# A change to a kernel

A Trainium2 kernel in raw Bass. Each change is traced through the code before it is run; then its result is given, and at the end why.

## The inputs

From the reference program:

~~~python
D_MODEL = 1024
BATCH = 1
SEQ = 512
DEPTH = 1
GDN_HEADS = 8
GDN_HEAD_DIM = 128
GDN_WIDTH = GDN_HEADS * GDN_HEAD_DIM
GDN_CHUNK = 64
CONV_K = 5
DIL_GROUPS = ((128, 1), (512, 4), (2048, 16))
DIL_N_GROUPS = 3
DIL_HEADS_PER_GROUP = 4
DIL_HEADS = DIL_N_GROUPS * DIL_HEADS_PER_GROUP
DIL_HEAD_DIM = 128
DIL_WIDTH = DIL_HEADS * DIL_HEAD_DIM
DIL_OUT_WIDTH = DIL_HEADS_PER_GROUP * DIL_HEAD_DIM
DIL_BLOCK = 64
REL_BUCKETS = 32
REL_MAX_DIST = 1024
D_FF = 4 * D_MODEL
EPS = 1e-6
NEG = -1e30
C_QA = 0
C_KA = C_QA + GDN_WIDTH
C_VA = C_KA + GDN_WIDTH
C_ZA = C_VA + GDN_WIDTH
C_AF = C_ZA + GDN_WIDTH
C_AB = C_AF + GDN_HEADS
C_BF = C_AB + GDN_HEADS
C_BB = C_BF + GDN_HEADS
C_QB = C_BB + GDN_HEADS
C_KB = C_QB + DIL_WIDTH
C_VB = C_KB + DIL_WIDTH
C_GA = C_VB + DIL_WIDTH
C_GB = C_GA + D_MODEL
IN_COLS = C_GB + D_MODEL
GRID_W = 64
HEAD_DIM = 64
RWKV_HEADS = 8
RWKV_WIDTH = RWKV_HEADS * HEAD_DIM
DECAY_RANK = 64
ICLR_RANK = 64
GATE_RANK = 128
NA_HEADS = 8
N_GROUPS = 4
def setup_inputs(seed=0):
    out = dict(first_inputs(seed))
    for name, value in second_inputs(seed + 1).items():
        if name != "x":
            out[name + "_2"] = value
    return out
def setup_inputs(seed=0):
    import zlib
    import numpy as np
    out = dict(_drawn_inputs(seed))
    spreads = {}
    factors = {'norm1_g_2': 5.305,
     'w_up_f_2': 3.574,
     'w_up_b_2': 3.596,
     'k_a_2': 2.777,
     'lnx_g_2': 64.0,
     'lnx_b_2': 64.0,
     'q_gain_2': 25.886,
     'k_gain_2': 27.119,
     'rpb_2': 31.662,
     'b_gate_2': 25.955,
     'norm2_g_2': 11.932,
     'b_router_group_2': 64.0,
     'b_router_expert_2': 28.2,
     'k_k_2': 7.341}
    for name, (base, spread) in spreads.items():
        noise = np.random.default_rng([zlib.crc32(name.encode()), seed]).standard_normal(out[name].shape)
        drawn = base * np.exp(spread * noise) if base else spread * noise
        out[name] = __import__('jax').numpy.asarray(drawn.astype(out[name].dtype))
    for name, factor in factors.items():
        out[name] = (out[name] * factor).astype(out[name].dtype)
    return out
~~~

## The kernel

This version passes the check below. Parts that the changes do not touch are left out, as marked.

~~~python
import math
from contextlib import ExitStack, contextmanager
from collections import namedtuple
import numpy as np
import concourse.bass as bass
from concourse import mybir
F32 = mybir.dt.float32
F32R = mybir.dt.float32r
ALU = mybir.AluOpType
ACT = mybir.ActivationFunctionType
AX = mybir.AxisListType.X
U32 = mybir.dt.uint32
ds = bass.ds
P = 128
T = 512
NT = T // P
D = 1024
KT = D // P
# ... lines 19 to 31 left out
RW = 512
R_LORA = 3 * RW
N_Q, N_K, N_V = 1920, 2432, 2944
N_GA, N_GB = 3456, 4480
# ... lines 36 to 98 left out
def bcast_rows(row, n, width, parts=P):
# ... lines 100 to 123 left out
        self.used.append(self.nc.alloc_semaphore(name=f"{self.name}_{name}"))
        return self.used[-1]
    def sems(self, name, n):
        return [self.sem(f"{name}{i}") for i in range(n)]
    def sb(self, name, shape, dt=F32):
        return self.ctx.enter_context(self.nc.sbuf_tensor(f"{self.name}_{name}", shape, dt))
    def banks(self, n=8):
        return [self.ctx.enter_context(self.nc.psum_tensor(f"{self.name}_bank{i}", [P, 512], F32)) for i in range(n)]
    def block(self):
        return self.ctx.enter_context(self.nc.Block())
# ... lines 134 to 140 left out
def norm_phase(nc, G, name, gain, first=None, gains=None, parts=None, early=()):
# ... lines 142 to 148 left out
        bank = ph.banks()
        block = ph.block()
        done = 1 if gains is not None else 0
# ... lines 152 to 241 left out
        def _(pe):
            if first is not None:
                pe.wait_ge(s.const_in, 16)
            for t in range(NT):
                pe.wait_ge(s.h_ready, t + 1)
                turn_rows(pe, bank[2 * t:2 * t + 2], h[:, t, :], G.c("ident"), s.turned)
# ... lines 248 to 258 left out
        w_in_sem = ph.sems("w_in", 2)
        hh = ph.sb("hh", [P, KT, T], F32R)
        hl = ph.sb("hl", [P, KT, T], F32R)
# ... lines 262 to 264 left out
        bias = ph.sb("bias", [P, DHG, LINES, P])
# ... lines 266 to 271 left out
        bank = ph.banks()
        block = ph.block()
        LW = LINE + 1
        obT = G.obT[:].rearrange("p h (l s) -> p h l s", s=SIG)
# ... lines 276 to 281 left out
        cols = [(C_QB, C_KB)[m % 2] + (m // 2) * DHG * P if m < 6 else C_VB + (m - 6) * DHG * P for m in range(W9)]
        order = (0, 1, 6, 2, 3, 4, 7, 5, 8)
# ... lines 284 to 519 left out
def products(pe, bank, left, right, pairs, start=True, stop=True):
    for n, (l, r) in enumerate(pairs):
        pe.matmul(bank, left(0, l), right(0, r), start=(start and n == 0), stop=False)
        pe.matmul(bank, left(0, l), right(1, r), start=False, stop=False)
        ins = pe.matmul(bank, left(1, l), right(0, r), start=False, stop=(stop and n == len(pairs) - 1))
    return ins
# ... lines 526 to 528 left out
    xr = G.X[:].rearrange("p a b -> p (a b)")
    return xr[:, 0:256].rearrange("p (k c) -> p k c", k=KT), [xr[:, a:a + D].rearrange("p (k c) -> p k c", k=KT) for a in (2 * D, 3 * D)]
def gdn_phase(nc, G, w_in, dt_row, alog_row, convw, norm_col, hh, hl, gc_dram, nt_dram, inv_dram, early, gate_cols, gates_dram, logits_back):
    with Phase(nc, "gdn", "small h_h h_l ab abs_ sc1 sc2 sc3 gd cum cums expd gt turned gts gc_out gcb hi lo proj conv sq vs zs "
# ... lines 533 to 560 left out
        gst = ph.sb("gst", [P, T])
# ... lines 562 to 567 left out
        bank = ph.banks()
        block = ph.block()
        xr, yr, hr = (a.rearrange("p a b -> p (a b)") for a in (G.X[:], G.Y[:], G.hT[:]))
# ... lines 571 to 578 left out
        units = 2 * KT - 2
        nblocks = 4 * GH + units
# ... lines 581 to 585 left out
        cols = (None, C_KA, C_QA, C_VA, C_ZA)
# ... lines 587 to 605 left out
        def emptied(r):
            g, b = place_of(r)
            if b == 0:
                return s.gs, unit_of(r) + 1
            return (s.zs, g + 1) if b == 4 else (s.conv, 3 * g + b)
# ... lines 611 to 633 left out
            def store(u):
                sp.wait_ge(s.gs, u + 1)
                sp.dma_start(gates_dram[u // 2, :, u % 2, :], gst[:]).then_inc(s.gate_out, 16)
# ... lines 637 to 708 left out
            def lower(r):
                if r < nblocks:
                    pool.wait_ge(s.hi, r + 1)
                    pool.tensor_tensor(ws[:, r % 2, 1], raw[r], ws[:, r % 2, 0], ALU.subtract).then_inc(s.lo, 1)
# ... lines 713 to 976 left out
            def higher(r):
                if r < nblocks:
                    act.wait_ge(w_ready[r % 2], 16 * (r // 2) + 16)
                    if r >= 2:
                        act.wait_ge(s.proj, r - 1)
                    act.activation(ws[:, r % 2, 0], raw[r], ACT.Copy).then_inc(s.hi, 1)
# ... lines 983 to 993 left out
            def gate(u):
                r = block_of(u)
                act.wait_ge(s.proj, r + 1)
                if u:
                    act.wait_ge(s.gate_out, 16 * u)
                act.activation(gst[:], bank[r % 2][:, :], ACT.Copy).then_inc(s.gs, 1)
# ... lines 1000 to 1100 left out
        def _(dve):
# ... lines 1102 to 1215 left out
            for p in periods:
# ... lines 1217 to 1257 left out
                if i is not None:
                    take_yz(i, 2)
# ... lines 1260 to 1269 stand in the diff
        wbs = ph.sb("wbs", [P, 2, 2, kb, P], F32R)
# ... lines 1271 to 1276 stand in the diff
        hh, hl = parts
        xr = G.X[:].rearrange("p a b -> p (a b)")
        wb = xr[:, wb_room * D:wb_room * D + 2 * kb * P].rearrange("p (j k c) -> p j k c", j=2, k=kb)
        branch = [G.oaT[:, k, :] for k in range(ka)] + [G.obT[:, k, :] for k in range(kb)]
        @block.sync
        def _(sp):
# ... lines 1283 to 1293 left out
            def load_logits(q):
                if q < 2:
                    sp.sem_inc(sg_ready[q], 16)
                else:
                    sp.wait_ge(s.mixed, q - 1)
                    sp.dma_start(sg[:, q % 2], gates_dram[q]).then_inc(sg_ready[q % 2], 16)
            load_logits(0)
            load_logits(1)
# ... lines 1302 to 1307 stand in the diff
                if q < last:
                    load_logits(q)
            sp.wait_ge(s.b_l, KT)
# ... lines 1311 to 1352 left out
        def _(act):
            def high_a(q):
                act.wait_ge(a_ready[q % 2], 16 * (q // 2) + 16)
                if q >= 2:
                    act.wait_ge(s.a_mm, q - 1)
                act.activation(was[:, q % 2, 0], wa[q % 2], ACT.Copy).then_inc(s.a_h, 1)
            def high_b(q):
                act.wait_ge(b_ready[q % 2], 16 * (q // 2) + 16)
                if q >= 2:
                    act.wait_ge(s.b_mm, q - 1)
                act.activation(wbs[:, q % 2, 0], wb[:, q % 2], ACT.Copy).then_inc(s.b_h, 1)
            def split(k):
                act.activation(oh[:, k, :], branch[k], ACT.Copy).then_inc(s.o_h, 1)
# ... lines 1366 to 1387 stand in the diff
            high_b(1)
            sigmoids(1)
# ... lines 1390 to 1394 left out
        def _(dve):
# ... lines 1396 to 1400 left out
            for q in range(KT):
                j = q % 2
                dve.wait_ge(s.sig, q + 1)
                for n, done in enumerate((s.a_mm, s.b_mm)):
                    if q == last:
# ... lines 1406 to 1597 stand in the diff
    with Phase(nc, name, "w_h w_l m_h m_l done bsq mean broot gain_in x_ready xsq xroot h_ready turned parted up_in up_h up_l "
               "rows_out route_in logits chain") as ph:
# ... lines 1600 to 1604 left out
        bank = ph.banks()
        block = ph.block()
# ... lines 1607 to 1740 left out
        def _(pool):
            for k in range(KT):
                pool.wait_ge(s.w_h, k + 1)
                pool.tensor_tensor(ws[:, k, 1], wr[:, out_room[k % 4], :], ws[:, k, 0], ALU.subtract).then_inc(s.w_l, 1)
            if first_up is not None:
                pool.wait_ge(s.up_h, 1)
                pool.tensor_tensor(ms[:, :, 1, 0:DE], first_up[0][:], ms[:, :, 0, 0:DE], ALU.subtract)
# ... lines 1748 to 1828 left out
        bank = ph.banks()
        block = ph.block()
# ... lines 1831 to 2021 left out
        bank = ph.banks(3)
        block = ph.block()
        @block.sync
        def _(sp):
            for q in range(2):
                load_experts(sp, weights, q, q)
# ... lines 2028 to 2042 left out
        def _(act):
            act.wait_ge(s.dif, 1)
            act.activation(w4[:, 1], w4[:, 1], ACT.Exp).then_inc(s.e1, 1)
            act.wait_ge(s.dif, 2)
            act.activation(c1[:, 6], c1[:, 6], ACT.Exp).then_inc(s.e2, 1)
# ... lines 2048 to 2145 left out
        wgu, wd, g_ready, u_ready, dn_ready = weights[3:]
        h_in, y_out = (ph.sems(n, 2) for n in ("h_in", "y_out"))
        bank = ph.banks()
        block = ph.block()
        hT, Y = G.hT[:].rearrange("p k t -> p (k t)"), G.Y[:].rearrange("p t d -> p (t d)")
# ... lines 2151 to 2155 left out
        order = [0, 1, 2] + [n for m in range(6) for n in (NEXP // 2 + m, 3 + 2 * m, 4 + 2 * m)]
# ... lines 2157 to 2191 left out
        def _(pool):
            for q in range(PAIRS):
                j = q % 2
                if q >= 2:
                    pool.wait_ge(s.turned, 2 * (q - 1))
                pool.indirect_dma_start(hg[:, j, :], None, rows_dram, bass.IndirectOffsetOnAxis(rows[:, pair_of[q]:pair_of[q] + 1], 0)
                                        ).then_inc(h_in[j], 16)
# ... lines 2199 to 2322 left out
        yg = ph.sb("yg", [P, 2 * NT, D])
        block = ph.block()
        @block.gpsimd
        def _(pool):
            for m in range(2 * NT):
                pool.indirect_dma_start(yg[:, m, :], None, y_dram, bass.IndirectOffsetOnAxis(place[:, m // 2, m % 2:m % 2 + 1], 0)
                                        ).then_inc(got[m], 16)
# ... lines 2330 to 2341 left out
        def _(sp):
            for t in range(NT):
                sp.wait_ge(s.sum, t + 1)
                sp.dma_start(out[0, t * P:(t + 1) * P, :], G.X[:, t, :]).then_inc(s.out, 16)
            sp.wait_ge(s.out, 16 * NT)
def grid_attention_phase(nc, G, w_in, rpb, gains, hh, hl, x_dram, early):
    PAIR, UNITS = 4, 8
    with Phase(nc, "na", "toep small hi lo proj copied sqd ssq lnd rn qk vtr vtok masked logits taken negmax expd "
# ... lines 2350 to 2354 left out
        bias = ph.sb("bias", [P, 8, 14, 64])
# ... lines 2356 to 2364 left out
        bank = ph.banks()
        block = ph.block()
# ... lines 2367 to 2369 left out
        cols = (N_Q, N_K, N_V)
# ... lines 2371 to 2400 left out
        def _(pool):
            for r in range(last):
                pool.wait_ge(s.hi, r + 1)
                pool.tensor_tensor(ws[:, r % 2, 1], wr[:, r % 2], ws[:, r % 2, 0], ALU.subtract).then_inc(s.lo, 1)
# ... lines 2405 to 2489 left out
            def higher(r):
                if r < last:
                    act.wait_ge(w_ready[r % 2], 16 * (r // 2) + 16)
                    if r >= 2:
                        act.wait_ge(s.proj, r - 1)
                    act.activation(ws[:, r % 2, 0], wr[:, r % 2], ACT.Copy).then_inc(s.hi, 1)
# ... lines 2496 to 2561 left out
        def _(dve):
# ... lines 2563 to 2614 left out
            for i in range(PAIR):
                for m in range(UNITS):
# ... lines 2617 to 2623 left out
                    if m == 3 and i + 1 < PAIR:
                        unit_q(i + 1)
# ... lines 2626 to 2636 stand in the diff
        mu = ph.sb("mu", [P, 4, 9])
# ... lines 2638 to 2654 left out
        vb = ph.sb("vb", [P, T])
# ... lines 2656 to 2661 left out
        blk = ph.sb("blk", [64, HB, HB])
# ... lines 2663 to 2669 stand in the diff
        GA = xr[:, 0:2048].rearrange("p (e d n c) -> p e d n c", e=2, d=2, n=NT)
        NN = xr[:, 2048:4096].rearrange("p (d e n c) -> p d e n c", d=2, e=2, n=NT)
# ... lines 2672 to 2680 left out
        AN, CT, BT, CN = range(4)
        A_, R_ = range(2)
        incl, strict = (G.c("le"), G.c("ge")), (G.c("lt"), G.c("gt"))
        wv = w_in.rearrange("(k p) c -> p k c", p=P)
        raw = [hr[:, q * D:q * D + D].rearrange("p (k c) -> p k c", k=KT) for q in range(2)]
        nt_rows = nt_dram.rearrange("(b r) (j i) -> b j r i", b=NBLK, j=HB)
# ... lines 2687 to 2695 stand in the diff
            return a.rearrange("p n c -> p (n c)")
        def wide(bank_):
            return bank_[:, :].rearrange("p (n c) -> p n c", n=NT)
        def hd(e):
            return slice(HR * e, HR * e + HR)
# ... lines 2701 to 2709 stand in the diff
            if q < LORA:
                return mul[:, q, t:t + 1]
            j = (q - LORA) % 3
            return mu[:, (q - LORA) // 3, 3 * j + t:3 * j + t + 1]
# ... lines 2714 to 2717 left out
        def _(sp):
            def load(q):
                if q < 2:
                    sp.sem_inc(s.w_in, 16)
                elif q < nblocks:
# ... lines 2723 to 2728 stand in the diff
            for dst, src in ((mul[:], A.mu_lora), (mu[:], A.mu_rkv), (par[:], A.rw_par), (a0[:], A.a0), (gup[:], A.g_up[0]),
# ... lines 2730 to 2744 stand in the diff
                        src = NN[c0].rearrange("p d e n c -> p (d e n) c")
                        sp.dma_start(nt_rows[(b % 2) * 4 + b // 2], src[:, :, c0]).then_inc(s.nt_out, 16)
# ... lines 2747 to 2759 left out
                    for b in range(NBLK):
# ... lines 2761 to 2774 stand in the diff
            def lower(q):
                if q < nblocks:
                    pool.wait_ge(s.hi, q + 1)
                    pool.tensor_tensor(ws[:, q % 2, 1], raw[q] if q < 2 else wr[:], ws[:, q % 2, 0], ALU.subtract).then_inc(s.lo, 1)
# ... lines 2779 to 2789 left out
            def solve(g):
# ... lines 2791 to 2803 left out
                pool.tensor_copy(XX[:, 1], X.rearrange("q i j -> q j i")).then_inc(s.sub, 1)
                c.clear()
            for q in range(6):
# ... lines 2807 to 2829 stand in the diff
                    pool.wait_ge(s.kd, g + 1)
# ... lines 2831 to 2842 left out
        def _(pe):
            todo = []
            def fill(n):
                for _ in range(n):
                    if not todo:
                        return
# ... lines 2849 to 2860 stand in the diff
                                   [(k, k)], start=(k == 0), stop=(k == KT - 1))
                    if k == KT - 1:
                        ins.then_inc(s.proj, 1)
# ... lines 2864 to 2926 left out
            def gram_n(g, m):
# ... lines 2928 to 2933 stand in the diff
                    pe.wait_ge(s.shift, LORA + 3 * g + 3)
# ... lines 2935 to 3037 left out
            for o in range(16):
                up(o)
# ... lines 3040 to 3050 stand in the diff
                    fill(5 if g is not None else 3)
# ... lines 3052 to 3134 left out
        def _(act):
            def higher(q):
                if q < nblocks:
                    act.wait_ge(s.w_in, 16 * q + 16)
                    if q >= 2:
# ... lines 3140 to 3150 stand in the diff
                if r % 2 == 0:
                    act.activation(ft[:, b, d, R_], bank[7][:, :], ACT.Exp)
                    act.activation(Kz[:, d], bank[7][:, :], ACT.Exp, scale=-1.0).then_inc(s.ex, 1)
# ... lines 3154 to 3160 left out
            def root(g):
# ... lines 3162 to 3164 left out
                act.activation(rn[:], rn[:], ACT.Exp, scale=-0.5).then_inc(s.rn, 1)
            def rates(g):
                act.wait_ge(s.af, 8)
# ... lines 3168 to 3180 stand in the diff
                act.activation(dst, src, ACT.Copy).then_inc(s.tok, 1)
            higher(0)
# ... lines 3183 to 3210 left out
            higher(7)
# ... lines 3212 to 3226 stand in the diff
                    rates(g)
# ... lines 3228 to 3247 stand in the diff
                    act.activation(ysb[:], bank[6][:, :], ACT.Copy).then_inc(s.yc, 1)
                if g is not None:
                    take(g, 0)
# ... lines 3251 to 3262 stand in the diff
                if i is not None:
                    act.wait_ge(s.var, i + 1)
                    act.activation(rn[:], bank[7][:, :], ACT.Ln, bias=G.eps[:, 1:2], scale=1.0 / HR).then_inc(s.rvl, 1)
# ... lines 3266 to 3275 left out
        def _(dve):
# ... lines 3277 to 3283 stand in the diff
                for e in range(2):
# ... lines 3285 to 3300 left out
            def unit(g):
                dve.wait_ge(s.rn, g + 1)
                c.link(dve.scalar_tensor_tensor(kk[:], rkv[:, 1, :], par[:, g, 0:1], rn[:], ALU.mult, ALU.mult))
# ... lines 3304 to 3497 left out
def build(nc, A, out):
# ... lines 3499 to 3501 left out
    nt_dram = nc.dram_tensor("diagonal_blocks", (64, HB * HB), F32, kind="Internal").ap()
    gates_dram = nc.dram_tensor("gate_logits", (KT, P, 2, T), F32, kind="Internal").ap()
    inv_dram = nc.dram_tensor("inverse_blocks", (4 * 32, HB * HB), F32, kind="Internal").ap()
    x_dram = nc.dram_tensor("residual_rows", (T, D), F32, kind="Internal").ap()
    ob_dram = nc.dram_tensor("branch_rows", (P, NT * T), F32, kind="Internal").ap()
# ... lines 3507 to 3509 left out
    with ExitStack() as ctx:
        G = Shared()
        G.const = ctx.enter_context(nc.sbuf_tensor("const", [P, NCONST], F32))
        G.X = ctx.enter_context(nc.sbuf_tensor("X", [P, NT, D], F32))
        G.hT = ctx.enter_context(nc.sbuf_tensor("hT", [P, KT, T], F32))
        G.c = lambda n, a=0, b=None: G.const[:, CC[n][0] + a:CC[n][0] + (CC[n][1] if b is None else b)]
        G.eps = ctx.enter_context(nc.sbuf_tensor("eps", [P, 4], F32))
        G.Y = ctx.enter_context(nc.sbuf_tensor("Y", [P, NT, D], F32))
        G.row_sums = ctx.enter_context(nc.sbuf_tensor("row_sums", [P, 6, NT], F32))
        G.mT = G.Y[:].rearrange("p t (a c) -> p (t a) c", a=2)
        room = G.Y[:].rearrange("p t d -> p (t d)")[:, 0:2048].rearrange("p (b k c) -> p b k c", b=2, k=KT)
# ... lines 3521 to 3527 stand in the diff
                   early=[(room[:, n], wi[:, :, c0:c0 + P], 0) for n, c0 in enumerate((C_QB, C_KB))])
        with nc.sbuf_tensor("obT1", [P, NT, T], F32) as G.obT:
# ... lines 3530 to 3532 left out
            with nc.sbuf_tensor("oaT1", [P, KT, T], F32) as G.oaT, nc.sbuf_tensor("hh1", [P, KT, T], F32R) as hh, \
                    nc.sbuf_tensor("hl1", [P, KT, T], F32R) as hl:
# ... lines 3535 to 3542 left out
        with nc.sbuf_tensor("split1", [P, KT, 2, T], F32R) as ms, nc.sbuf_tensor("hh3", [P, KT, T], F32R) as hh, \
                nc.sbuf_tensor("hl3", [P, KT, T], F32R) as hl, nc.sbuf_tensor("wu", [P, KT, DE], F32) as wu:
# ... lines 3545 to 3547 left out
        w_in2 = A.w_in_2[0]
        wi2 = w_in2.rearrange("(k p) c -> p k c", p=P)
        with branches(nc, G, 2):
            with nc.sbuf_tensor("hh2", [P, KT, T], F32R) as hh, nc.sbuf_tensor("hl2", [P, KT, T], F32R) as hl:
                norm_phase(nc, G, "n3", None, None, gains, (hh, hl),
                           [(room[:, n], wi2[:, :, c0:c0 + P], 0) for n, c0 in enumerate((N_Q, N_K))])
# ... lines 3554 to 3562 stand in the diff
                      router=(A.w_router, A.b_router, logits))
# ... lines 3564 to 3571 left out
            ready = [ex.sems(n, 6) for n in ("g_ready", "u_ready", "dn_ready")]
# ... lines 3573 to 3595 left out
~~~

## The check

Each version is built for the chip and then run in the instruction-level simulator with its race detector on. The run must end, and the outputs must be finite and agree with the reference within bounds. A version can fail by a data race, a semaphore race, a deadlock, NaN or inf, wrong values, a read of memory that it has not written, or a refusal by the build. The simulator fills memory that was never written with NaN and refuses most reads of bytes that still belong to an earlier tile.

## Change 1, to the kernel above

~~~diff
--- before.py
+++ after.py
@@ -1260,10 +1260,10 @@
                     chain(i)
                 convolve(10)
                 c.clear()
-def merge_from_logits(nc, G, name, w_a, w_b, gate_view, w_out, parts, gates_dram, wg, wa, sg, wb_room, out_room):
+def merge_from_logits(nc, G, name, w_a, w_b, gate_view, w_out, parts, gates_dram, wg, wa, sg, wb_room, out_room, gate_bias=None):
     ka, kb = w_a.shape[0] // P, w_b.shape[0] // P
     last = KT - 1
-    with Phase(nc, name, "o_h o_l gate_h first_l second_l gate_in a_h a_l b_h b_l gate_mm a_mm b_mm sig part mixed next_in") as ph:
+    with Phase(nc, name, "o_h o_l gate_h first_l second_l gate_in bias_in a_h a_l b_h b_l gate_mm a_mm b_mm sig part mixed next_in") as ph:
         s = ph.s
         a_ready, b_ready, sg_ready = (ph.sems(n, 2) for n in ("a_ready", "b_ready", "sg_ready"))
         was = ph.sb("was", [P, 2, 2, ka, P], F32R)
@@ -1271,6 +1271,7 @@
         wgs = ph.sb("wgs", [P, 2, 2, KT, P], F32R)
         oh = ph.sb("oh", [P, ka + kb, T], F32R)
         ol = ph.sb("ol", [P, ka + kb, T], F32R)
+        gb = ph.sb("gb", [P, KT, 2])
         bank = ph.banks()
         block = ph.block()
         va, vb = (w.rearrange("(k p) c -> p k c", p=P) for w in (w_a, w_b))
@@ -1302,6 +1303,8 @@
             sp.dma_start(wg[1], gate_view).then_inc(s.gate_in, 16)
             load_branches(0)
             load_branches(1)
+            if gate_bias is not None:
+                sp.dma_start(gb[:], gate_bias).then_inc(s.bias_in, 16)
             sp.dma_start(G.X[:, out_room[0], :], w_out[0:P, :]).then_inc(s.next_in, 16)
             for q in range(2, KT):
                 load_branches(q)
@@ -1366,22 +1369,30 @@
             def sigmoids(q):
                 if q < last:
                     act.wait_ge(sg_ready[q % 2], 16 * (q // 2) + 16)
-                    act.activation(sg[:, q % 2], sg[:, q % 2], ACT.Sigmoid).then_inc(s.sig, 1)
+                    if gate_bias is None:
+                        act.activation(sg[:, q % 2], sg[:, q % 2], ACT.Sigmoid).then_inc(s.sig, 1)
+                        return
+                    if q == 0:
+                        act.wait_ge(s.bias_in, 16)
+                    for n in range(2):
+                        ins = act.activation(sg[:, q % 2, n, :], sg[:, q % 2, n, :], ACT.Sigmoid, bias=gb[:, q, n:n + 1])
+                    ins.then_inc(s.sig, 1)
                     return
                 act.wait_ge(s.mixed, q - 1)
                 for n in range(2):
                     act.wait_ge(s.gate_mm, n + 1)
-                    act.activation(sg[:, q % 2, n, :], bank[6 + n][:, :], ACT.Sigmoid).then_inc(s.sig, 1)
+                    act.activation(sg[:, q % 2, n, :], bank[6 + n][:, :], ACT.Sigmoid,
+                                   bias=gb[:, q, n:n + 1] if gate_bias is not None else 0.0).then_inc(s.sig, 1)
             act.activation(wgs[:, 0, 0], wg[0], ACT.Copy).then_inc(s.gate_h, 1)
             high_a(0)
             split(0)
             split(1)
             act.wait_ge(s.gate_in, 16)
             act.activation(wgs[:, 1, 0], wg[1], ACT.Copy).then_inc(s.gate_h, 1)
-            for k in range(2, 6):
+            for k in range(2, ka - 2):
                 split(k)
             high_b(0)
-            for k in range(6, ka + kb):
+            for k in range(max(2, ka - 2), ka + kb):
                 split(k)
             sigmoids(0)
             high_a(1)
@@ -1406,192 +1417,6 @@
                         dve.wait_ge(s.sig, q + n + 1)
                     dve.wait_ge(done, q + 1)
                     dve.tensor_tensor(sg[:, j, n, :], sg[:, j, n, :], bank[2 * j + n][:, :], ALU.mult).then_inc(s.part, 1)
-                dve.wait_ge(s.part, 2 * q + 2)
-                dve.tensor_tensor(G.mT[:, q, :], sg[:, j, 0, :], sg[:, j, 1, :], ALU.add).then_inc(s.mixed, 1)
-def merge_phase(nc, G, name, w_a, w_b, wg_dram, cols, w_out, gate_bias, parts, gate_room, ready, rooms):
-    ka, kb = w_a.shape[0] // P, w_b.shape[0] // P
-    with Phase(nc, name, "o_h o_l gate_h gate_l a_h a_l b_h b_l gate_mm a_mm b_mm sig part mixed bias_in next_in") as ph:
-        s = ph.s
-        a_ready, b_ready, g_ready = (ph.sems(n, 2) for n in ("a_ready", "b_ready", "g_ready"))
-        was = ph.sb("was", [P, 2, ka, P], F32R)
-        wbs = ph.sb("wbs", [P, 2, kb, P], F32R)
-        wgs = ph.sb("wgs", [P, 3, 2, KT, P], F32R)
-        oh = ph.sb("oh", [P, ka + kb, T], F32R)
-        ol = ph.sb("ol", [P, ka + kb, T], F32R)
-        gb = ph.sb("gb", [P, KT, 2])
-        bank = ph.banks()
-        block = ph.block()
-        va, vb, vg = (w.rearrange("(k p) c -> p k c", p=P) for w in (w_a, w_b, wg_dram))
-        hh, hl = parts
-        sg_room, wb_room, out_room = rooms
-        xr, hr = (t[:].rearrange("p a b -> p (a b)") for t in (G.X, G.hT))
-        wg = [hr[:, a * D:a * D + D].rearrange("p (k c) -> p k c", k=KT) for a in gate_room]
-        wa = [hr[:, a * D:a * D + ka * P].rearrange("p (k c) -> p k c", k=ka) for a in range(4) if a not in gate_room]
-        wb = xr[:, wb_room * D:wb_room * D + 2 * kb * P].rearrange("p (j k c) -> p j k c", j=2, k=kb)
-        sg = xr[:, sg_room * D:(sg_room + 2) * D].rearrange("p (j n t) -> p j n t", j=2, n=2)
-        branch = [G.oaT[:, k, :] for k in range(ka)] + [G.obT[:, k, :] for k in range(kb)]
-        def unit(q, n):
-            return 2 * (q - ready) + n
-        @block.sync
-        def _(sp):
-            def load_gates(q):
-                for n in range(2):
-                    u = unit(q, n)
-                    if u < 2 and ready == 0:
-                        sp.sem_inc(g_ready[n], 16)
-                        continue
-                    if u >= 2:
-                        sp.wait_ge(s.gate_l, u - 1)
-                    sp.dma_start(wg[n], vg[:, :, cols[n] + q * P:cols[n] + (q + 1) * P]).then_inc(g_ready[n], 16)
-            def load_branches(q):
-                c0 = slice(q * P, (q + 1) * P)
-                if q == 0 and ready:
-                    sp.sem_inc(a_ready[0], 16)
-                else:
-                    if q >= 2:
-                        sp.wait_ge(s.a_l, q - 1)
-                        sp.wait_ge(s.b_l, q - 1)
-                    sp.dma_start(wa[q % 2], va[:, :, c0]).then_inc(a_ready[q % 2], 16)
-                sp.dma_start(wb[:, q % 2], vb[:, :, c0]).then_inc(b_ready[q % 2], 16)
-            for q in range(ready, 2):
-                load_gates(q)
-                if q == 0:
-                    load_branches(0)
-            if ready:
-                load_branches(0)
-            if gate_bias is not None:
-                sp.dma_start(gb[:], gate_bias).then_inc(s.bias_in, 16)
-            for q in range(KT):
-                if q + 2 < KT:
-                    load_gates(q + 2)
-                if q + 1 < KT:
-                    load_branches(q + 1)
-            for k in range(2):
-                if k:
-                    sp.wait_ge(s.b_l, KT)
-                sp.dma_start(G.X[:, out_room[k], :], w_out[k * P:(k + 1) * P, :]).then_inc(s.next_in, 16)
-            sp.wait_ge(s.next_in, 32)
-        @block.gpsimd
-        def _(pool):
-            def low_gate(q, n):
-                u = unit(q, n)
-                pool.wait_ge(s.gate_h, u + 1)
-                pool.tensor_tensor(wgs[:, u % 3, 1], wg[n], wgs[:, u % 3, 0], ALU.subtract).then_inc(s.gate_l, 1)
-            def low_branches(q):
-                pool.wait_ge(s.a_h, q + 1)
-                pool.tensor_tensor(was[:, 1], wa[q % 2], was[:, 0], ALU.subtract).then_inc(s.a_l, 1)
-                pool.wait_ge(s.b_h, q + 1)
-                pool.tensor_tensor(wbs[:, 1], wb[:, q % 2], wbs[:, 0], ALU.subtract).then_inc(s.b_l, 1)
-            if ready == 0:
-                low_gate(0, 0)
-                low_gate(0, 1)
-                low_gate(1, 0)
-            low_branches(0)
-            if ready == 0:
-                low_gate(1, 1)
-            for q in range(KT):
-                if q + 2 < KT:
-                    low_gate(q + 2, 0)
-                    low_gate(q + 2, 1)
-                if q + 1 < KT:
-                    low_branches(q + 1)
-        @block.tensor
-        def _(pe):
-            def gates(q):
-                for n in range(2):
-                    u = unit(q, n)
-                    pe.wait_ge(s.gate_l, u + 1)
-                    if u >= 4:
-                        pe.wait_ge(s.sig, u - 3)
-                    products(pe, bank[4 * (q % 2) + 2 + n][:, :], lambda part, k: wgs[:, u % 3, part, k, :],
-                             lambda part, k: (hh, hl)[part][:, k, :], [(k, k) for k in range(KT)]).then_inc(s.gate_mm, 1)
-            for q in range(ready, 2):
-                gates(q)
-            for q in range(KT):
-                j = q % 2
-                if q >= 2:
-                    pe.wait_ge(s.mixed, q - 1)
-                pe.wait_ge(s.a_l, q + 1)
-                for k in range(ka):
-                    if q == 0:
-                        pe.wait_ge(s.o_l, k + 1)
-                    ins = products(pe, bank[4 * j][:, :], lambda part, k: was[:, part, k, :],
-                                   lambda part, k: ol[:, k, :] if part else oh[:, k, :], [(k, k)], start=(k == 0), stop=(k == ka - 1))
-                ins.then_inc(s.a_mm, 1)
-                pe.wait_ge(s.b_l, q + 1)
-                for k in range(kb):
-                    if q == 0:
-                        pe.wait_ge(s.o_l, ka + k + 1)
-                    ins = products(pe, bank[4 * j + 1][:, :], lambda part, k: wbs[:, part, k, :],
-                                   lambda part, k: ol[:, ka + k, :] if part else oh[:, ka + k, :], [(k, k)], start=(k == 0), stop=(k == kb - 1))
-                ins.then_inc(s.b_mm, 1)
-                if q + 2 < KT:
-                    gates(q + 2)
-        @block.scalar
-        def _(act):
-            def high_gate(q, n):
-                u = unit(q, n)
-                act.wait_ge(g_ready[n], 16 * (u // 2) + 16)
-                if u >= 3:
-                    act.wait_ge(s.gate_mm, u - 2)
-                    act.wait_ge(s.gate_l, u - 2)
-                act.activation(wgs[:, u % 3, 0], wg[n], ACT.Copy).then_inc(s.gate_h, 1)
-            def high_a(q):
-                act.wait_ge(a_ready[q % 2], 16 * (q // 2) + 16)
-                if q:
-                    act.wait_ge(s.a_mm, q)
-                act.activation(was[:, 0], wa[q % 2], ACT.Copy).then_inc(s.a_h, 1)
-            def high_b(q):
-                act.wait_ge(b_ready[q % 2], 16 * (q // 2) + 16)
-                if q:
-                    act.wait_ge(s.b_mm, q)
-                act.activation(wbs[:, 0], wb[:, q % 2], ACT.Copy).then_inc(s.b_h, 1)
-            def split(k):
-                act.activation(oh[:, k, :], branch[k], ACT.Copy).then_inc(s.o_h, 1)
-            def sigmoids(q):
-                if q >= 2:
-                    act.wait_ge(s.mixed, q - 1)
-                for n in range(2):
-                    act.wait_ge(s.gate_mm, unit(q, n) + 1)
-                    act.activation(sg[:, q % 2, n, :], bank[4 * (q % 2) + 2 + n][:, :], ACT.Sigmoid,
-                                   bias=gb[:, q, n:n + 1] if gate_bias is not None else 0.0).then_inc(s.sig, 1)
-            if ready == 0:
-                high_gate(0, 0)
-                high_gate(0, 1)
-                high_gate(1, 0)
-            high_a(0)
-            for k in range(4):
-                split(k)
-            high_b(0)
-            for k in range(4, ka + kb):
-                split(k)
-            if gate_bias is not None:
-                act.wait_ge(s.bias_in, 16)
-            if ready == 0:
-                high_gate(1, 1)
-                sigmoids(0)
-                sigmoids(1)
-            for q in range(KT):
-                if q + 2 < KT:
-                    high_gate(q + 2, 0)
-                    high_gate(q + 2, 1)
-                if q + 1 < KT:
-                    high_a(q + 1)
-                    high_b(q + 1)
-                if q + 2 < KT:
-                    sigmoids(q + 2)
-        @block.vector
-        def _(dve):
-            for k in range(ka + kb):
-                dve.wait_ge(s.o_h, k + 1)
-                dve.tensor_tensor(ol[:, k, :], branch[k], oh[:, k, :], ALU.subtract).then_inc(s.o_l, 1)
-            for q in range(KT):
-                j = q % 2
-                for n, done in enumerate((s.a_mm, s.b_mm)):
-                    if q >= ready:
-                        dve.wait_ge(s.sig, unit(q, n) + 1)
-                    dve.wait_ge(done, q + 1)
-                    dve.tensor_tensor(sg[:, j, n, :], sg[:, j, n, :], bank[4 * j + n][:, :], ALU.mult).then_inc(s.part, 1)
                 dve.wait_ge(s.part, 2 * q + 2)
                 dve.tensor_tensor(G.mT[:, q, :], sg[:, j, 0, :], sg[:, j, 1, :], ALU.add).then_inc(s.mixed, 1)
 def out_phase(nc, G, name, w_out, rows, gain, ms, out_room, branch_gain=None, parts=None, first_up=None, rows_dram=None, router=None):
@@ -2626,11 +2451,11 @@
                     if m == 4 and i + 1 < PAIR:
                         unit_k(i + 1)
             take_out(PAIR - 1)
-def rwkv_phase(nc, G, w_in, A, hh, hl, ob_dram, nt_dram, inv_dram, early, gate_cols, gate_bias):
+def rwkv_phase(nc, G, w_in, A, hh, hl, ob_dram, nt_dram, inv_dram, early, gate_cols, gates_dram, logits_back):
     HR, PAIR, LORA = 64, 4, 3
     with Phase(nc, "rw", "w_in small set_ spill hi lo proj mid shift th up lwa sg af cum ex sq ssq rnl rn ar bz gr_n ntm nt_out nt_in "
                "nadd kd bona kz rf sub zero inv_out inv_in init x xs yz an ct w0 bt uu un su st rhs rr yy yc gr gm job tok krv "
-               "mean cen sqy var rvl rv yn yg gg fin bon bo vb ob_in gs gate_in chain pchain achain") as ph:
+               "mean cen sqy var rvl rv yn yg gg fin bon bo vb ob_in gs gate_out gate_in chain pchain achain") as ph:
         s = ph.s
         wr = ph.sb("wr", [P, KT, P])
         ws = ph.sb("ws", [P, 2, 2, KT, P], F32R)
@@ -2663,7 +2488,7 @@
         M = ph.sb("M", [P, HB, HB])
         XX = ph.sb("XX", [P, 2, HB, HB])
         outer = ph.sb("outer", [P, HB * HB])
-        gb = ph.sb("gb", [P, KT, 2])
+        gst = ph.sb("gst", [P, T])
         bank = ph.banks()
         block = ph.block()
         xr, hr = (a.rearrange("p a b -> p (a b)") for a in (G.X[:], G.hT[:]))
@@ -2687,9 +2512,21 @@
         nt_back = nt_dram.rearrange("(b d f) (j i) -> d b f j i", b=NBLK, d=2, j=HB)
         inv_out = inv_dram.rearrange("(a h m f) x -> a m h f x", a=2, h=NBLK // 2, m=4)
         inv_rows = inv_dram.rearrange("(b r) (i j) -> b i r j", b=NBLK, i=HB)
-        first_gate = LORA + 3 * PAIR
-        nblocks = first_gate + 4
-        gates = xr[:, 2048:4096].rearrange("p (u t) -> p u t", u=4)
+        order = [(o, None) for o in range(2 * LORA)]
+        begun = [len(order)]
+        for g, us in enumerate((2, 2, 2, 2, 6)):
+            u0 = 2 * g
+            order += [(None, u) for u in range(u0, u0 + us)]
+            if 0 < g < PAIR:
+                order += [(LORA + 3 * g + j, None) for j in range(3)]
+            begun.append(len(order))
+        nblocks = len(order)
+        number = {o: q for q, (o, u) in enumerate(order) if u is None}
+        gate_at = {u: q for q, (o, u) in enumerate(order) if u is not None}
+        units = len(gate_at)
+        def emptied(q):
+            o, u = order[q]
+            return (s.shift, o + 1) if u is None else (s.gs, u + 1)
         def chunk(d, st):
             return st if d == 0 else NT - 1 - st
         def flat(a):
@@ -2701,9 +2538,10 @@
         def B(d):
             return flat(TT[:, (CN, CT)[d], 0])
         def column(q):
-            if q >= first_gate:
-                return gate_cols[q - first_gate]
-            return R_LORA + q * P if q < LORA else (q - LORA) % 3 * RW + (q - LORA) // 3 * P
+            o, u = order[q]
+            if u is not None:
+                return gate_cols[u % 2] + u // 2 * P
+            return R_LORA + o * P if o < LORA else (o - LORA) % 3 * RW + (o - LORA) // 3 * P
         def goal(q):
             return (lo0, lo1, lo4[:])[q] if q < LORA else rkv[:, (q - LORA) % 3, :]
         def tap(q, t):
@@ -2723,6 +2561,9 @@
                     if q > 2:
                         sp.wait_ge(s.lo, q)
                     sp.dma_start(wr[:], wv[:, :, column(q):column(q) + P]).then_inc(s.w_in, 16)
+            def store(u):
+                sp.wait_ge(s.gs, u + 1)
+                sp.dma_start(gates_dram[u // 2, :, u % 2, :], gst[:]).then_inc(s.gate_out, 16)
             load(0)
             load(1)
             load(2)
@@ -2730,15 +2571,30 @@
                              (wup[0:HR, 0], A.w_up_f[0]), (wup[HR:P, 1], A.w_up_b[0]), (aup[0:HR, 0], A.a_up_f[0]),
                              (aup[HR:P, 1], A.a_up_b[0]), (w0[:, 0], bcast_rows(A.w0_f, 1, RW)), (w0[:, 1], bcast_rows(A.w0_b, 1, RW))):
                 sp.dma_start(dst, src).then_inc(s.small, 16)
-            sp.dma_start(gb[:], gate_bias).then_inc(s.spill, 16)
             sp.dma_start(ob_dram, G.obT[:].rearrange("p t c -> p (t c)")).then_inc(s.spill, 16)
             for q in range(3, 6):
                 load(q)
             for p in periods:
                 i, g = stages(p)
-                if g is not None:
-                    for q in range(3 * g + 6, 3 * g + 9):
-                        load(q)
+                b0 = begun[p + 1]
+                if p == -1:
+                    load(b0)
+                    load(b0 + 1)
+                    load(b0 + 2)
+                    store(0)
+                    load(b0 + 3)
+                    store(1)
+                    load(b0 + 4)
+                else:
+                    store(2 * p + 2)
+                    load(b0 + 3)
+                    store(2 * p + 3)
+                    load(b0 + 4)
+                    load(b0 + 5)
+                if i is not None and g is not None:
+                    load(b0 + 6)
+                    load(b0 + 7)
+                if g is not None:
                     sp.wait_ge(s.ntm, 4 * g + 4)
                     for b in range(NBLK):
                         c0 = slice(b * HB, (b + 1) * HB)
@@ -2761,14 +2617,20 @@
                         c0 = slice(b * HB, (b + 1) * HB)
                         dst = TT[c0].rearrange("p m e n c -> p (m e n) c")
                         sp.dma_start(dst[:, :, c0], inv_rows[(b % 2) * 4 + b // 2]).then_inc(s.inv_in, 16)
-            load(nblocks - 1)
             sp.wait_ge(s.yy, PAIR - 1)
             for dst, view in early:
                 sp.dma_start(dst, view).then_inc(s.gate_in, 16)
+            sp.wait_ge(s.yz, 6 * PAIR)
+            sp.wait_ge(s.gate_out, 16 * 4)
+            for dst, q in logits_back:
+                sp.dma_start(dst, gates_dram[q]).then_inc(s.gate_in, 16)
+            for u in range(units - 4, units):
+                store(u)
             sp.wait_ge(s.uu, 8 * (PAIR - 1) + 7)
             sp.dma_start(G.obT[:].rearrange("p t c -> p (t c)"), ob_dram).then_inc(s.ob_in, 16)
             sp.wait_ge(s.ob_in, 16)
-            sp.wait_ge(s.gate_in, 16 * len(early))
+            sp.wait_ge(s.gate_in, 16 * (len(early) + len(logits_back)))
+            sp.wait_ge(s.gate_out, 16 * units)
         @block.gpsimd
         def _(pool):
             c = Chain(pool, s.pchain)
@@ -2807,23 +2669,22 @@
                 lower(q)
             for p in periods:
                 i, g = stages(p)
-                if i is not None:
+                b0 = begun[p + 1]
+                if i is None:
+                    for q in range(b0, b0 + 4):
+                        lower(q)
+                else:
+                    lower(b0 + 2)
+                    lower(b0 + 3)
                     whole(i)
                     mask_b(i, 0)
-                if g is not None and i is not None:
-                    lower(3 * g + 5)
-                if i is not None:
+                    if g is not None:
+                        lower(b0 + 4)
                     mask_b(i, 1)
-                if g is not None:
-                    lower(3 * g + 6)
-                else:
-                    lower(nblocks - 2)
-                if i is not None:
+                    lower(b0 + 5 if g is not None else b0 + 4)
                     mask_b(i, 2)
-                if g is None:
-                    lower(nblocks - 1)
-                if g is not None:
-                    lower(3 * g + 7)
+                    lower(b0 + 6 if g is not None else b0 + 5)
+                if g is not None:
                     pool.wait_ge(s.nt_out, 128 * (g + 1))
                     for e in range(2):
                         pool.tensor_tensor(NTc[:, e], NTc[:, e], Xs[:, e], ALU.add).then_inc(s.nadd, 1)
@@ -2849,12 +2710,10 @@
                     q, k = todo.pop(0)
                     if k == 0:
                         pe.wait_ge(s.lo, q + 1)
-                        if q >= first_gate + 2:
-                            pe.wait_ge(s.gs, q - first_gate - 1)
-                        elif q >= 2:
-                            pe.wait_ge(s.shift, q - 1)
-                        g = (q - LORA) // 3
-                        if g > 0 and (q - LORA) % 3 == 0 and q <= first_gate:
+                        if q >= 2:
+                            pe.wait_ge(*emptied(q - 2))
+                        if q in begun[1:]:
+                            g = begun.index(q)
                             pe.wait_ge(s.tok, 7 * g)
                             pe.wait_ge(s.vb, g)
                     ins = products(pe, bank[q % 2][:, :], lambda part, k: ws[:, q % 2, part, k, :], lambda part, k: (hh, hl)[part][:, k, :],
@@ -2928,6 +2787,8 @@
                 e, d = m // 2, m % 2
                 if m == 0:
                     pe.wait_ge(s.shift, LORA + 3 * g + 2)
+                    if g == 0:
+                        pe.wait_ge(s.gs, 2)
                 elif m == 1:
                     pe.wait_ge(s.ex, 4 * g + 4)
                 elif m == 2:
@@ -3040,11 +2901,9 @@
                 fill(1 + o % 2)
             for p in periods:
                 i, g = stages(p)
-                if i is not None and g is not None:
-                    todo = [(q, k) for q in range(3 * g + 3, 3 * g + 6) for k in range(KT)]
-                elif g is None:
-                    todo = [(q, k) for q in range(first_gate, nblocks) for k in range(KT)]
-                if i is not None:
+                todo = [(q, k) for q in range(begun[p + 1], begun[p + 2]) for k in range(KT)]
+                if i is not None:
+                    fill(16)
                     x_mm(i, 0)
                     fill(3)
                     yz_mm(i, 0)
@@ -3140,11 +2999,11 @@
                         act.wait_ge(s.proj, q - 1)
                     act.activation(ws[:, q % 2, 0], raw[q] if q < 2 else wr[:], ACT.Copy).then_inc(s.hi, 1)
             def middle(q):
-                act.wait_ge(s.proj, q + 1)
+                act.wait_ge(s.proj, number[q] + 1)
                 g = (q - LORA) // 3
                 if g > 0:
                     act.wait_ge(s.vb, g)
-                act.activation(goal(q), bank[q % 2][:, :], ACT.Copy, scale=tap(q, 1)).then_inc(s.mid, 1)
+                act.activation(goal(q), bank[number[q] % 2][:, :], ACT.Copy, scale=tap(q, 1)).then_inc(s.mid, 1)
             def decays(g, r):
                 d, b = r // 2, g % 2
                 act.wait_ge(s.cum, 4 * g + r + 1)
@@ -3168,13 +3027,16 @@
                 for d in range(2):
                     act.activation(kd[:, d, :], af[:, d, g, :], ACT.Identity, bias=par[:, g, 5:6], scale=par[:, g, 1:2]).then_inc(s.ar, 1)
             def gate(u):
-                act.wait_ge(s.proj, first_gate + u + 1)
-                act.activation(gates[:, u], bank[(first_gate + u) % 2][:, :], ACT.Sigmoid, bias=gb[:, u // 2, u % 2:u % 2 + 1]).then_inc(s.gs, 1)
+                q = gate_at[u]
+                act.wait_ge(s.proj, q + 1)
+                if u:
+                    act.wait_ge(s.gate_out, 16 * u)
+                act.activation(gst[:], bank[q % 2][:, :], ACT.Copy).then_inc(s.gs, 1)
             def take(g, t):
                 act.wait_ge(s.job, 7 * g + t + 1)
                 src = four(bank[(g + t) % 2])
                 if t == 0 and g == 0:
-                    act.wait_ge(s.spill, 32)
+                    act.wait_ge(s.spill, 16)
                 if t == 2:
                     act.activation(vz[:, 0:HR], bank[(g + t) % 2][:, 0:HR], ACT.Copy)
                 dst = (tk[:, 0, 0], tk[:, 1, 0], vtok[:], tk[:, 0, 1], tk[:, 1, 1], RV[:, 0], RV[:, 1])[t]
@@ -3212,15 +3074,24 @@
             act.preload_act_table_set("natural_log_exp_and_others")
             for p in periods:
                 i, g = stages(p)
+                b0 = begun[p + 1]
+                if i is not None:
+                    gate(2 * p + 2)
+                    higher(b0 + 2)
+                    gate(2 * p + 3)
+                    higher(b0 + 3)
                 if g is not None:
                     q = LORA + 3 * g
                     if i is not None:
                         middle(q)
-                        higher(q + 2)
+                        higher(b0 + 4)
                     decays(g, 0)
                     if i is not None:
                         middle(q + 1)
-                        higher(q + 3)
+                        higher(b0 + 5)
+                    else:
+                        gate(0)
+                        higher(b0 + 2)
                     square(g)
                     decays(g, 1)
                     root(g)
@@ -3228,20 +3099,22 @@
                     decays(g, 2)
                     if i is not None:
                         middle(q + 2)
-                        higher(q + 4)
+                        higher(b0 + 6)
+                    else:
+                        gate(1)
+                        higher(b0 + 3)
                     decays(g, 3)
                 if g is None:
-                    higher(nblocks - 2)
-                    act.wait_ge(s.yz, 6 * PAIR)
-                    gate(0)
+                    gate(units - 4)
+                    higher(b0 + 4)
                 if i is not None:
                     for st in range(NT):
                         for d in range(2):
                             act.wait_ge(s.uu, 8 * i + 2 * st + d + 1)
                             act.activation(un[:, d, st % 2, :], bank[3 + 2 * d][:, 0:P], ACT.Copy, scale=-1.0).then_inc(s.un, 1)
                         if g is None and st == 0:
-                            higher(nblocks - 1)
-                            gate(1)
+                            gate(units - 3)
+                            higher(b0 + 5)
                     act.wait_ge(s.yy, i + 1)
                     if i:
                         act.wait_ge(s.fin, i)
@@ -3251,12 +3124,12 @@
                     take(g, 1)
                     take(g, 2)
                 if g is None:
-                    gate(2)
+                    gate(units - 2)
                 if i is not None:
                     act.wait_ge(s.cen, i + 1)
                     act.activation(sq[:], ysb[:], ACT.Square).then_inc(s.sqy, 1)
                 if g is None:
-                    gate(3)
+                    gate(units - 1)
                 if g is not None:
                     take(g, 3)
                     take(g, 4)
@@ -3277,7 +3150,7 @@
             c = Chain(dve, s.chain)
             def neighbours(q):
                 dve.wait_ge(s.mid, q + 1)
-                dst, src = goal(q), bank[q % 2]
+                dst, src = goal(q), bank[number[q] % 2]
                 c.link(dve.scalar_tensor_tensor(dst[:, 1:T], src[:, 0:T - 1], tap(q, 0), dst[:, 1:T], ALU.mult, ALU.add))
                 dve.scalar_tensor_tensor(dst[:, 0:T - 1], src[:, 1:T], tap(q, 2), dst[:, 0:T - 1], ALU.mult, ALU.add).then_inc(s.shift, 1)
             def take_x(i, l):
@@ -3521,7 +3394,7 @@
         wi = A.w_in[0].rearrange("(k p) c -> p k c", p=P)
         def block(view, c0):
             return view[:, :, c0:c0 + P]
-        logits = G.X[:].rearrange("p a b -> p (a b)")[:, 0:2 * D].rearrange("p (j n t) -> p j n t", j=2, n=2)
+        logits, gate_room = (G.X[:].rearrange("p a b -> p (a b)")[:, a:a + 2 * D].rearrange("p (j n t) -> p j n t", j=2, n=2) for a in (0, 2 * D))
         def at(a):
             return G.hT[:].rearrange("p k t -> p (k t)")[:, a * D:a * D + D].rearrange("p (k c) -> p k c", k=KT)
         norm_phase(nc, G, "n1", A.ln_mix_pre, (A.x, A.const),
@@ -3554,9 +3427,10 @@
                 grid_attention_phase(nc, G, w_in2, A.rpb, A.gains, hh, hl, x_dram,
                                      [(at(q), block(wi2, R_LORA + q * P)) for q in range(2)])
                 rwkv_phase(nc, G, w_in2, A, hh, hl, ob_dram, nt2_dram, inv2_dram,
-                           [(at(0)[:, 0:4], A.w_o_rwkv[0].rearrange("(k p) c -> p k c", p=P)[:, :, 0:P])],
-                           (N_GA, N_GB, N_GA + P, N_GB + P), A.gate_bias)
-                merge_phase(nc, G, "m2", A.w_o_rwkv[0], A.w_o_na[0], w_in2, (N_GA, N_GB), A.w_out_2[0], A.gate_bias, (hh, hl), (2, 3), 2, (2, 1, (0, 1, 2, 3)))
+                           [(at(0)[:, 0:4], A.w_o_rwkv[0].rearrange("(k p) c -> p k c", p=P)[:, :, 0:P]), (at(1), block(wi2, N_GA + (KT - 1) * P))],
+                           (N_GA, N_GB), gates_dram, [(gate_room[:, q], q) for q in range(2)])
+                merge_from_logits(nc, G, "m2", A.w_o_rwkv[0], A.w_o_na[0], block(wi2, N_GB + (KT - 1) * P), A.w_out_2[0], (hh, hl), gates_dram,
+                                  [at(1), at(2)], [at(0)[:, 0:4], at(0)[:, 4:8]], gate_room, 1, (0, 1), A.gate_bias)
         logits = ctx.enter_context(nc.sbuf_tensor("logits", [P, NT, NGRP + NEXP], F32))
         with nc.sbuf_tensor("split2", [P, KT, 2, T], F32R) as ms:
             out_phase(nc, G, "o2", A.w_out_2[0], x_dram, A.norm2_g, ms, (0, 1, 2, 3), rows_dram=rows_dram,
~~~

### Trace

1. The hunks, in order.
 - `merge_from_logits`: new `gate_bias`, semaphore `bias_in`, tile `gb` [P,8,2].
 - Its sync queue: one DMA into `gb`.
 - Its scalar queue: bias in `sigmoids`; the split ranges become `range(2, ka - 2)` and `range(max(2, ka - 2), ka + kb)`.
 - `merge_phase` is deleted.
 - `rwkv_phase` header: semaphore `gate_out`; `gb` replaced by `gst` [P,512]; tables `order`, `begun`, `number`, `gate_at`, `emptied`.
 - Sync: new load order, `store(u)` to `gates_dram`, `logits_back` into X columns 2048 to 4095; `spill` loses one DMA.
 - Pool: new `lower` order. PE: new waits in `fill`, a `gs` wait in `gram_n`, `todo` reset every period, `fill(16)`.
 - Act: `middle`, `gate`, `higher` re-indexed. Vector: `neighbours` bank.
 - `build`: `gate_room`, and new calls for rw and m2.

2. The tables. `order` opens with o = 0..5, so `begun` = [6]. The tuple (2,2,2,2,6) adds units 0,1 (8); units 2,3 and o 6..8 (13); units 4,5 and o 9..11 (18); units 6,7 and o 12..14 (23); units 8..13 (29). Thus `nblocks` = 29 and `units` = 14, the first seven gate columns of two gates. `number` maps 6→10, 9→15, 12→20. Each parity equals that of o, so the PSUM bank of every r/k/v block is what it was. `neighbours` and `middle` use the same `bank[number[q] % 2]`.

3. Are all 29 blocks loaded, split high and split low once each? The printed names and `fill` counts fit periods p = -1..3, with i = p and g = p + 1 where they exist.
 - Sync: 0..5; then 6,7,8,9,10; 11..15; 16..20; 21..25; 26,27,28.
 - Pool: 0..5; 6..9; 10..14; 15..19; 20..24; 25..28.
 - Act: the opening reaches `higher(7)`; then 8,9; 10..14; 15..19; 20..24; 25..28.
 No gap or repeat. `load(q)` waits `s.lo` at q, so `wr` and `w_in` never have two DMAs in flight.

4. Units: act runs `gate` 0,1; 2,3; 4,5; 6,7; 8,9; then 10,11,12,13. Sync stores 0..9 in the periods and 10..13 at the end. `gate(u)` waits `gate_out` at 16u, and `store(u)` waits `gs` at u+1. One store is therefore in flight at a time, and `gst` is not overwritten while it is read. The Trainium skill warns that DMAs sharing a semaphore can fill each other's count; this serial chain excludes it.

5. First period: can it lock? `gate(0)` needs `proj` 7, so PE must do block 6; its low part needs `higher(6)`, which is in the opening. `higher(8)` needs `load(8)`, which needs `lower(7)`, which needs `higher(7)`, also in the opening. `lower(8)` then follows `higher(8)`, and `load(9)` follows `lower(8)` and `store(0)`. `gate(1)` needs `gate_out` 16, issued by then. The opening fills total 24 (`1 + o % 2` over 16), exactly blocks 3..5, so resetting `todo` drops nothing.

6. Who runs the 16 items of blocks 6 and 7? The new `fill(16)` stands under `if i is not None`, false at p = -1. The fills of the g part are left out. If there were none, `gate(0)` would wait for ever. The added `if g == 0: pe.wait_ge(s.gs, 2)` in `gram_n` relies on such fills coming earlier, and act places `gate(0)` and `gate(1)` among `decays`, where later periods place `middle`. The printed lines neither prove nor refute the fills, so this remains the main risk.

7. Middle period, p = 0. `todo` is 8..12, 40 items; the new `fill(16)` takes units 2 and 3, leaving 24 as before. Block 8 waits `emptied(6)` = `gs` 1, and through `begun.index(8)` = 1 waits `tok` 7 and `vb` 1, as block 6 did. These waits now precede `x_mm(i, 0)`. The `tok` increments come from the previous period's `take`. The line that increments `vb` is left out, so whether it can depend on `x_mm` stays open. `gate(3)` needs `store(2)`, which sync issues first in p = 0. `lower(12)`, `lower(13)` and `lower(14)` stand by the masks where blocks 8, 9 and 10 stood, and `load(15)` waits `lower(14)` as `load(11)` waited `lower(10)`.

8. Last period, p = 3: blocks 23..28. After `fill(16)`, 32 items remain, as before.
 - `gate(10)` needs `proj` 26 and `gate_out` 160 (`store(9)`, before `load(27)`). Block 25 needs `lower(25)`, placed before `whole(i)`.
 - `gate(11)` needs `gate_out` 176, so `store(10)`, which stands behind `sp.wait_ge(s.yz, 6 * PAIR)`. Can PE stall before yz 24 on block 28, whose `higher(28)` follows `gate(11)`? The old `gate(0)` waited yz 24 before `higher(nblocks - 1)` was issued, and the same 32 fills remain. Block 28 stands at the old last block's place, so PE reaches yz 24 first. The loop is open.
 - `load(28)`, ahead of that wait, needs `lower(27)` and so `higher(27)`, which directly follows `gate(10)`. No cycle.

9. Memory of `logits_back`: X columns 2048..4095 are `NN`. The old `gate` wrote `NN` after the same yz count of 24; now a DMA does. The rows read, q = 0 and 1, are units 0..3, and `sp.wait_ge(s.gate_out, 16 * 4)` closes the DRAM order. All other units land before the merge through `16 * units`. `gate_in` ends at 16·(2+2) = 64, matching four DMAs.

10. `early` now also writes `at(1)`, hT columns 1024..2047, after `yy` 3. The views over `hr` beyond `raw` are left out. `raw[1]` serves block 1 only, long finished. Another buffer there cannot be excluded by the printed lines.

11. m2 in `merge_from_logits`: ka = kb = 4. `wb_room` 1 gives X row 1, `gate_room` rows 2 and 3, and `out_room[0]` row 0, all disjoint. Row 1 receives the second `w_out` rows; `sp.wait_ge(s.b_l, KT)` stands just after the loop. `wg[0]` = `at(1)` is preloaded with the last column block of the first gate, and `wg[1]` = `at(2)` is loaded from `gate_view`. `wa[0]` is preloaded; `load_branches` is left out, and `wa[1]` must be fetched there. The splits run 0,1, then 2..7; with ka = 8 they are unchanged.

12. Bias: `gb` is written by its DMA, and act waits `bias_in` at `sigmoids(0)`, before every later read. The [P,1] fp32 operand is legal. `sig` rises once per q < 7, on the second activation, and the Trainium skill gives ScalarE a strict FIFO queue; the last q gives two, matching `q + n + 1`. m1 never reads `gb`.

13. Space: the two merges' weight tiles are equal, 8192+8192+16384 against 4096+4096+24576 bytes, with `gb` in both. rw grows by 1984 bytes and m1 by 64. `spill` now has one DMA and act waits 16.

14. Weighing: no printed line fails. The riskiest new access is the DMA into `NN`, closed by `sp.wait_ge(s.yz, 6 * PAIR)`. What remains is a possible hang if no first-period fill exists or `vb` follows `x_mm`, and less likely an unseen use of hT. The counts fit closely enough to forecast a pass.

Verdict before the run: it passes the check (chance of passing: 77 in 100).

### Result

The version passed the check. It also gave the right result on a Trainium2 chip.

## Why change 1 passed

A near version deadlocked:

~~~text
DeadlockException: Deadlock detected!
simulate(): machine quiescent with 25 timeline(s) still parked — deadlock:
  core 0 I-11509: parked on SemWait { wait: SyncWait { sync_type: semaphore, id: 170, ant_name: Some("rw_gs"), wait_mode: sem_ge_imm, wait_value: Some(3), wait_reg: None }, receive_overhead_ns: 0 }
  core 0 I-11775: parked on SemWait { wait: SyncWait { sync_type: semaphore, id: 104, ant_name: Some("rw_hi"), wait_mode: sem_ge_imm, wait_value: Some(11), wait_reg: None }, receive_overhead_ns: 35 }
[cut]
~~~

From that version to this one:

~~~diff
--- before.py
+++ after.py
@@ -3037,5 +3037,5 @@
                 src = four(bank[(g + t) % 2])
                 if t == 0 and g == 0:
-                    act.wait_ge(s.spill, 32)
+                    act.wait_ge(s.spill, 16)
                 if t == 2:
                     act.activation(vz[:, 0:HR], bank[(g + t) % 2][:, 0:HR], ACT.Copy)
~~~

The place where the change could most easily have broken is a semaphore count. The old sync queue raised `spill` twice, for `gb` and for `ob_dram`, so `act.wait_ge(s.spill, 32)` was right. The change removes `sp.dma_start(gb[:], gate_bias).then_inc(s.spill, 16)`, and one increment of 16 remains. The line that keeps the kernel right is `act.wait_ge(s.spill, 16)` in `take`. The rule comes from the code: a wait must not exceed the sum of its increments.

The near version differs only there, still waiting for 32. Its scalar queue stops for ever at `take(0, 0)`: the printed part of the message does not name that wait, but no other line differs and the version that waits for 16 passes. The rest fits. Before that `take` the scalar queue has run `gate(0)`, `gate(1)` and `higher` up to block 9, so `gs` ends at 2 and `hi` at 10. I-11775 waits for `rw_hi` 11, which `lower(10)` needs, and I-11509 waits for `rw_gs` 3, likely `store(2)` on the sync queue. Both increments come from the scalar queue in the next period, behind the stuck `take`.

The wait for `hi` 11 as `lower(10)` also means that `higher(9)` ran, and with it `gate(1)`: the tensor queue did multiply blocks 6 and 7 in the first period.

The trace in hindsight. The forecast was right. Step 13 decided the point on which the near version fails: "`spill` now has one DMA and act waits 16". Step 14 ranked the DMA into `NN` higher, though that was not what the near version broke. Recounted: 29 blocks, 14 units, 24 opening fills, 48 - 16 = 32 items left in the last period.

Steps 6, 7, 10 and 11 rested partly on left-out lines: the first-period fills, the increment of `vb`, the hT views and `load_branches`; the period numbering in step 3 was inferred. The pass settles these for the simulator: the fills exist, and neither `vb` nor the hT use caused a failure. The right chip result is reported separately.

To carry over. When a change removes a DMA that increments a shared semaphore, add up the increments that remain and compare them with every wait on that semaphore, even in another engine's code.
